# Transformer block with dilated attention, then two differential-attention layers with gated FFNs

A Trainium2 kernel in raw Bass, and a series of changes to it. Each change is traced through the code, then its result is given.

The kernel is raw Bass: each engine runs its own program and semaphores alone order them. SP streams weight triples into `raw[0..2]`, ACT and VectorE split each into `whi` and `wlo`, and PE multiplies from those, with `loaded` (32 per triple), `hi_done`, `lo_done` and `used` counting triples per slot. Attention runs as 16 units per pass, in which `scores`, `maxima`, `exps`, `turn_probs`, `read_pt`, `outputs` and `read_out` hand a unit on through rotating PSUM sets and `ebuf` buffers. A first block is followed by a hardware loop of two layers, each made of an FFN, attention and a second FFN. Each layer norm takes ALPHA times the residual plus its branch, held in `xres` divided by ALPHA, which is why `ln_eps` is `EPS2 / ALPHA ** 2`.

## The inputs

The reference program's inputs, by name, type and shape:

~~~text
x: float32 [1, 256, 1024]
positions: int32 [1, 256]
ln1_g: float32 [1, 1024]
w_in: float32 [1, 1024, 5120]
q_norm_a: float32 [1, 64]
k_norm_a: float32 [1, 64]
q_norm_b: float32 [1, 64]
k_norm_b: float32 [1, 64]
sinks: float32 [1, 8]
w_branch_a: float32 [1, 256, 1024]
w_branch_b: float32 [1, 512, 1024]
w_out: float32 [1, 1024, 1024]
ln2_g: float32 [1, 1024]
w_up: float32 [1, 1024, 4096]
w_down: float32 [1, 4096, 1024]
positions_2: int32 [1, 256]
w_in_2: float32 [2, 1024, 2304]
w_out_2: float32 [2, 1024, 1024]
diff_lambda_2: float32 [2, 4, 64]
diff_subln_g_2: float32 [2, 128]
swa_sink_2: float32 [2, 8]
ffn1_w_in_2: float32 [2, 1024, 5632]
ffn1_w_out_2: float32 [2, 2816, 1024]
ffn2_w_in_2: float32 [2, 1024, 5632]
ffn2_w_out_2: float32 [2, 2816, 1024]
ln_g_2: float32 [2, 3, 1024]
ln_b_2: float32 [2, 3, 1024]
~~~

## The kernel

This version passes the check below. Parts that the changes do not touch are left out, as marked.

~~~python
import math
from contextlib import ExitStack
import numpy as np
import concourse.bass as bass
from concourse import mybir
P = 128
TOK = 256
TT = TOK // P
DM = 1024
KD = DM // P
HD = 64
N1 = 5120
DIL_W = 768
DIL_G, DIL_SLOTS = 3, 4
V1, QB1, KB1, VB1, QKV1 = 2 * DIL_W, 3 * DIL_W, 3 * DIL_W + 512, 3 * DIL_W + 640, 3 * DIL_W + 768
OA_W = DIL_SLOTS * HD
FF1 = 4 * DM
N2 = 2304
DK2, DV2, SQ2, SK2, SV2 = 512, 1024, 1536, 2048, 2176
FF2 = 2816
LAYERS = 2
KV = 2
ALPHA = (2.0 * LAYERS) ** 0.25
EPS1, EPS2 = 1e-6, 1e-5
LAMBDA_INIT = [0.8 - 0.6 * math.exp(-0.3 * l) for l in range(LAYERS)]
SCALE = HD ** -0.5
NEG = -1e30
ROPE1, ROPE2 = 8, 32
ROPES = ROPE1 + ROPE2
INV_FREQ = [float(v) for v in np.concatenate([
    np.float32(500000.0) ** (-np.arange(0, 16, 2, dtype=np.float32) / np.float32(16)),
    np.float32(10000.0) ** (-np.arange(0, 64, 2, dtype=np.float32) / np.float32(64))]).astype(np.float32)]
TWO_PI = (6.28125, 1.9350051879882812e-3, 3.0199159819567528e-7)
ROUND = 1.5 * 2.0 ** 23
PI_LOW = 3.1415925
SLOTS = 3
BW = 512
STRIP = (3, 3, 2)
# ... lines 39 to 41 left out
STEP_BLOCKS = (1, 1, 1, 1, 1, 1, 1, 1, 1, 1, 2, 2, 2, 2, 2, 2, 2, 0)
NORMS = ((24, 0), (24, 0), (10, QB1), (10, QB1))
MLP_S = FF1 // BW
FFN_H = BW // 2
FFN_S = FF2 // FFN_H
PROJ2 = ((0, BW), (DK2, BW), (SQ2, BW), (SK2, 2 * KV * HD), (DV2, BW))
S2 = len(PROJ2)
T_BRANCH = S1
T_WOUT1 = T_BRANCH + 1
T_MLP = T_WOUT1 + 2
T_LAYER = T_MLP + 2 * MLP_S
L_PROJ = FFN_S
L_WOUT = L_PROJ + S2
L_FFN2 = L_WOUT + 2
L_TRIPLES = L_FFN2 + FFN_S
UNITS = 16
# ... lines 58 to 64 left out
ALU = mybir.AluOpType
ACT = mybir.ActivationFunctionType
AX = mybir.AxisListType
def build(nc, x, positions, ln1_g, w_in, q_norm_a, k_norm_a, q_norm_b, k_norm_b, sinks, w_branch_a,
# ... lines 69 to 85 left out
    with ctx:
        def sb(name, shape, dt=F32):
            return ctx.enter_context(nc.sbuf_tensor(name, shape, dt))
        def sem(name):
            return ctx.enter_context(nc.semaphore(name))
# ... lines 91 to 153 left out
        ps = ctx.enter_context(nc.psum_tensor("ps", [P, 8, BW], F32))
# ... lines 155 to 204 left out
        def mlp_up(s):
            return T_MLP if isinstance(s, int) and s == 0 else T_MLP + 2 * s - 1
        def dil_unit(u):
            return u // TT, u % TT
        def pair_unit(u):
            return (u - UNITS // 2) // TT, u % TT
        def masked_rows(first, u):
            if first and u < UNITS // 2:
                w = (u % TT + 1) * P
                return [[(g * w, w, g) for g in range(DIL_G)]]
            w = (u % TT + 1) * P if first else TOK
            kind = 3 if first else 4 + u % TT
            return [[(r * w, w, kind)] for r in range(KV)]
        def mask_of(kind, w):
            return mask[:, kind, TOK - w:TOK]
        def load(sp, slot, t, dst, src, inc=32):
            if not isinstance(t, int) or t > 0:
                sp.wait_ge(lo_done[slot], t)
            sp.dma_start(dst, src).then_inc(loaded[slot], inc)
        def load_strip(sp, t, w, col, width):
            k = 0
            for j, n in enumerate(STRIP):
                load(sp, j, t, raw[j][:, 0:n, 0:width], w[:, k:k + n, ds(col, width)])
                k += n
        def load_ffn_in(sp, t, w, l, s):
            for j in range(2):
                load(sp, j, t, raw[j][:, :, FFN_H:BW], w[l, :, 4 * j:4 * j + 4, ds(s * FFN_H + FF2, FFN_H)], 16)
                sp.dma_start(raw[j][:, :, 0:FFN_H], w[l, :, 4 * j:4 * j + 4, ds(s * FFN_H, FFN_H)]).then_inc(loaded[j], 16)
        def load_ffn_out(sp, t, w, l, s):
            load(sp, 2, t, raw[2][:, :, :].rearrange("p (k h) n -> p k (h n)", h=2), w[l, s, :, :, :])
        def load_down(sp, t, s):
            k = 0
            for j, n in enumerate((2, 1, 1)):
                load(sp, j, t, raw[j][:, 0:2 * n, :].rearrange("p (k h) n -> p k (h n)", h=2),
                     w_down_r[s, :, k:k + n, :])
                k += n
        def load_ln(sp, l, j):
            n = XT1 * (l + 1) + (0, 1, 3)[j]
            sp.wait_ge(xt_src, 2 * n + 2)
            sp.dma_start(ln_g[:, :], ln_g_2[l, j, :].partition_broadcast(P)).then_inc(g_loaded, 16)
            sp.dma_start(ln_b[:, :], ln_b_2[l, j, :].partition_broadcast(P)).then_inc(g_loaded, 16)
        def load_ffn(sp, t, f, l):
            wi, wo = ffn_in_r[f], ffn_out_r[f]
            load_ffn_in(sp, t + 1, wi, l, 1)
            load_ffn_out(sp, t, wo, l, 0)
            load_ffn_in(sp, t + 2, wi, l, 2)
            load_ffn_out(sp, t + 1, wo, l, 1)
            load_ln(sp, l, 2 * f)
            with sp.Fori(3, FFN_S) as s:
                load_ffn_in(sp, t + s, wi, l, s)
                load_ffn_out(sp, t + s - 1, wo, l, s - 1)
        def load_strip2(sp, t, l, j, slots):
            col, width = PROJ2[j]
            for q in slots:
                k = sum(STRIP[:q])
                load(sp, q, t, raw[q][:, 0:STRIP[q], 0:width], w_in2_r[l, :, k:k + STRIP[q], col:col + width])
        block = ctx.enter_context(nc.Block())
        @block.sync
        def _(sp):
            for t in range(TT):
                sp.dma_start(xres[:, t, :], x_r[:, t, :]).then_inc(x_loaded, 16)
            sp.dma_start(ln_g[:, :], ln1_g[0, :].partition_broadcast(P)).then_inc(g_loaded, 16)
            load_strip(sp, 0, w_in_r, 0, BW)
            with sp.Fori(1, S1) as s:
                load_strip(sp, s, w_in_r, s * BW, BW)
            load(sp, 0, T_BRANCH, raw[0][:, :, :].rearrange("p (k h) n -> p k (h n)", h=2), wa_r[:, 0:2, :])
            for j in (1, 2):
                load(sp, j, T_BRANCH, raw[j][:, :, :].rearrange("p (k h) n -> p k (h n)", h=2),
                     wb_r[:, 2 * j - 2:2 * j, :])
            for s in range(2):
# ... lines 275 to 281 left out
            load_down(sp, T_LAYER - 1, MLP_S - 1)
            load_ffn_in(sp, T_LAYER, ffn_in_r[0], 0, 0)
            with sp.Fori(0, LAYERS) as l:
                t = T_LAYER + L_TRIPLES * l
                load_ffn(sp, t, 0, l)
                load_strip2(sp, t + L_PROJ, l, 0, (0, 1))
                load_ffn_out(sp, t + FFN_S - 1, ffn_out_r[0], l, FFN_S - 1)
                load_strip2(sp, t + L_PROJ, l, 0, (2,))
                for j in range(1, S2):
                    load_strip2(sp, t + L_PROJ + j, l, j, (0, 1, 2))
                load_ln(sp, l, 1)
                for s in range(2):
                    load_strip(sp, t + L_WOUT + s, w_out2_r[l], s * BW, BW)
                load_ffn_in(sp, t + L_FFN2, ffn_in_r[1], l, 0)
                load_ffn(sp, t + L_FFN2, 1, l)
                load_ffn_in(sp, t + L_TRIPLES, ffn_in_r[0], LAYERS - 1, 0)
                load_ffn_out(sp, t + L_FFN2 + FFN_S - 1, ffn_out_r[1], l, FFN_S - 1)
            for t in range(TT):
                sp.wait_ge(xt_src, 2 * (XT1 + XT1 * LAYERS) + t + 1)
                sp.dma_start(out_r[:, t, :], xres[:, t, :]).then_inc(stored, 16)
            sp.wait_ge(stored, 16 * TT)
        def rsqrt(pool, dst, src, scale, eps, done):
            pool.tensor_scalar(dst, src, scale, eps, ALU.mult, ALU.add)
            pool.drain()
            pool.tensor_tensor(dst, dst, half[:, 0:dst.shape[-1]], ALU.pow).then_inc(done, 1)
        def norm_pool(pool, q):
            for t in range(TT):
                pool.wait_ge(var_ready, 2 * q + t + 1)
                pool.tensor_tensor(lrs[:, t:t + 1], mv[:, t, 1:2], ln_eps[:, :], ALU.add)
                pool.drain()
                pool.tensor_tensor(lrs[:, t:t + 1], lrs[:, t:t + 1], half[:, 0:1], ALU.pow).then_inc(lrs_ready, 1)
            for t in range(TT):
                pool.wait_ge(ln_scaled, 2 * q + t + 1)
                pool.tensor_tensor(xres[:, t, :], xres[:, t, :], ln_b[:, :], ALU.add).then_inc(xt_src, 1)
        def rms_pool(pool, i):
            for t in range(TT):
                pool.wait_ge(rms_sum, 2 * i + t + 1)
                rsqrt(pool, lrs[:, t:t + 1], mv[:, t, 1:2], 1.0 / DM, EPS1, rms_rstd)
        @block.gpsimd
        def _(pool):
            pool.memset(half[:, :], -0.5)
            pool.memset(ln_eps[:, :], EPS2 / ALPHA ** 2)
            pool.memset(per_head[:, :], 1.0 / (2 * HD))
            pool.memset(ident[:, :], 0.0)
# ... lines 326 to 331 left out
            for j, g in enumerate((q_norm_a, k_norm_a, q_norm_b, k_norm_b)):
                pool.dma_start(gain[:, j, :], g[0, :].partition_broadcast(P)).then_inc(const_loaded, 16)
            pool.dma_start(sink1[:, :], sinks[0, :].partition_broadcast(P)).then_inc(const_loaded, 16)
            pool.dma_start(sink2[:, :, :], swa_sink_2.partition_broadcast(P)).then_inc(const_loaded, 16)
            pool.dma_start(subg[:, :, :], diff_subln_g_2.partition_broadcast(P)).then_inc(const_loaded, 16)
# ... lines 337 to 347 left out
            for kind, least in ((0, 0), (5, 0), (3, 1)):
                pool.affine_select(out=mask[:, kind, 0:P], in_=mask[:, kind, 0:P], compare_op=ALU.is_ge,
                                   fill=NEG, base=-least, pattern=[[1, P]], channel_multiplier=-1)
            pool.drain().then_inc(mask_pool, 1)
            for i, (heads, _) in enumerate(NORMS):
                pool.wait_ge(head_ss, i + 1)
                rsqrt(pool, rstd[:, 0:heads], ssum[:, 0:heads], 1.0 / HD, EPS1, head_rstd)
            for s in range(S1_GATES, S1):
                pool.wait_ge(proj_out, 2 * s + 2)
                g = gates[:, :, (s - S1_GATES) * BW:(s - S1_GATES + 1) * BW]
                pool.tensor_scalar(g, g, 0.5, 0.5, ALU.mult, ALU.add).then_inc(gate_half, 1)
            rms_pool(pool, 1)
            with pool.Fori(0, LAYERS) as l:
# ... lines 361 to 373 left out
        def split_hi(act, slot, t, n, width=BW):
            act.wait_ge(loaded[slot], 32 * (t + 1))
            if not isinstance(t, int) or t > 0:
                act.wait_ge(used[slot], t)
            act.activation(whi[slot][:, 0:n, 0:width], raw[slot][:, 0:n, 0:width], ACT.Copy).then_inc(hi_done[slot], 1)
        def split_lo(dve, slot, t, n, width=BW):
            dve.wait_ge(hi_done[slot], t + 1)
            dve.tensor_tensor(wlo[slot][:, 0:n, 0:width], raw[slot][:, 0:n, 0:width],
                              whi[slot][:, 0:n, 0:width].bitcast(F32), ALU.subtract).then_inc(lo_done[slot], 1)
        def split_round(split, eng, t, width=BW, after=(3, 3), after_width=BW):
            split(eng, 2, t, STRIP[2], width)
            split(eng, 0, t + 1, after[0], after_width)
            split(eng, 1, t + 1, after[1], after_width)
        def gate_plan():
            blocks, at = [], 0
            for n in STEP_BLOCKS:
                blocks.append(range(at, at + n))
                at += n
            assert at == (S1 - S1_SOLID) * KD
            step_of = {b: i for i, r in enumerate(blocks) for b in r}
            ends = [step_of[s * KD + sum(STRIP[:j + 1]) - 1] for s in range(S1 - S1_SOLID) for j in range(SLOTS)]
            splits = {0: [(2, S1_SOLID, STRIP[2])]}
            for c in range(3, len(ends) + 3):
                s, j = S1_SOLID + c // 3, c % 3
                splits.setdefault(ends[c - 3] + 1, []).append((j, s, STRIP[j] if s < S1 else 4))
            reads = {ends[3 * s + 2] + 1: S1_SOLID + s for s in range(S1 - S1_SOLID)}
            return blocks, splits, reads
        def xt_act(act, n, tiles=KD):
            for t in range(TT):
                for b in range(2):
                    m = min(4, tiles - 4 * b)
                    act.wait_ge(xt_tr, 4 * n + 2 * t + b + 1)
                    act.activation(xt_hi[:, 4 * b:4 * b + m, t * P:(t + 1) * P],
                                   ps[:, 2 * t + b, 0:m * P].rearrange("p (k n) -> p k n", k=m),
                                   ACT.Copy).then_inc(xt_hi_done, 1)
        def paired(ap, heads):
            return ap.rearrange("p (g r d) -> p r g d", r=KV, d=HD)[:, heads // 4]
        def read_strip(act, done, parts, banks, func=ACT.Copy, scale=1.0):
            act.wait_ge(used[2], done)
            for t in range(TT):
# ... lines 414 to 430 left out
        def read_gate(act, s):
            c = (s - S1_GATES) * BW
            read_strip(act, s + 1, [(0, BW, lambda t: gates[:, t, c:c + BW])], (0, 1), ACT.Tanh, 0.5)
        def read_proj2(act, t, j):
            col, width = PROJ2[j]
            if col == SQ2:
                parts = [(4 * r * HD, 4 * HD, lambda i, r=r: paired(proj[:, i, col:col + width], 4 * r)) for r in range(KV)]
            else:
                parts = [(0, width, lambda i: proj[:, i, col:col + width])]
            read_strip(act, t + L_PROJ + j + 1, parts, (2 * (j % 2), 2 * (j % 2) + 1))
        def read_qk(act, base, events, bank0, tiles, banks):
            for e in events:
                m = min(2, tiles - 2 * e)
                act.wait_ge(qk_tr, base + e + 1)
                act.activation(qkt[:, 2 * e:2 * e + m, :],
                               ps[:, bank0 + e % banks, 0:m * TOK].rearrange("p (k n) -> p k n", k=m),
                               ACT.Copy).then_inc(qk_out, 1)
        def set_of(first, u):
            b = 2 + 2 * (u % 2) if first else 2 * (u % 3)
            return ps[:, b:b + 2, :].rearrange("p b n -> p (b n)")
        def width_of(first, u):
            if first and u < UNITS // 2:
                return DIL_G * P * (u % TT + 1)
            if first:
                return KV * P * (u % TT + 1)
            return TOK if u < UNITS // 2 else KV * TOK
        def exps(act, first, base, u):
            act.wait_ge(top_ready, base + u + 1)
            i = u % 4
            e = ebuf[u % 3]
            if u < UNITS // 2:
                if first:
                    w = width_of(first, u)
                    act.activation(e[:, 0:w], e[:, 0:w], ACT.Exp, bias=ntop[:, i, 0:1],
                                   accum_out=den[:, i, 0:1]).then_inc(e_ready, 1)
                    return
                for r in range(2):
                    o = act.activation(e[:, r * TOK:(r + 1) * TOK], set_of(first, u)[:, r * BW:r * BW + TOK],
                                       ACT.Exp, bias=ntop[:, i, r:r + 1], scale=SCALE, accum_out=den[:, i, r:r + 1])
                o.then_inc(e_ready, 1)
                return
            w = width_of(first, u) // KV
            for r in range(KV):
                act.activation(e[:, r * w:(r + 1) * w], e[:, r * w:(r + 1) * w], ACT.Exp,
                               bias=ntop[:, i, r:r + 1], accum_out=den[:, i, r:r + 1])
            act.activation(esink[:, i, :], dsink[:, i, :], ACT.Exp).then_inc(e_ready, 1)
        def read_pt(act, first, base, u):
            w = width_of(first, u)
            act.wait_ge(pt_ready, base + u + 1)
            if u >= 2:
                act.wait_ge(o_ready, base + u - 1)
            act.activation(ptb[u % 2][:, 0:w], set_of(first, u)[:, 0:w], ACT.Copy).then_inc(pt_out, 1)
        def head_square(act, i):
            heads, col = NORMS[i]
            if i > 0:
                act.wait_ge(head_ss, i)
            act.drain()
            act.activation(square[:, 0:heads * HD], proj[:, i % 2, col:col + heads * HD], ACT.Square).then_inc(head_sq, 1)
        def rms_act(act, i):
            for t in range(TT):
                act.activation(normed[:, t, :], xres[:, t, :], ACT.Square,
                               accum_out=mv[:, t, 1:2]).then_inc(rms_sum, 1)
        def hidden_act(act, g, done, par, ffn):
            act.wait_ge(used[1 if ffn else 2], done)
            w = FFN_H if ffn else BW
            for t in range(TT):
                o = act.activation(hid_a[:, t, 0:w], ps[:, 2 * par + t, 0:w], ACT.Silu if ffn else ACT.Relu)
            o.then_inc(hid_act, 1)
        def ht_act(act, g, par, ffn):
            act.wait_ge(hid_tr, g + 1)
            k = (FFN_H if ffn else BW) // P
            src = ps[:, 2 * par:2 * par + k // 2, :].rearrange("p b n -> p (b n)")
            act.activation(ht_hi[:, 0:k, :].rearrange("p k n -> p (k n)"), src, ACT.Copy).then_inc(ht_hi_done, 1)
        def ffn_act(act, t, g, after):
            def step(s, par, n=(4, 4)):
                hidden_act(act, g + s - 1, t + s, 1 - par, True)
                split_hi(act, 2, t + s - 1, 4)
                ht_act(act, g + s - 1, 1 - par, True)
                split_hi(act, 0, t + s + 1, n[0])
                split_hi(act, 1, t + s + 1, n[1])
# ... lines 511 to 580 left out
            def step(s, par, after=(3, 3)):
                hidden_act(act, s - 1, mlp_up(s - 1) + 1, 1 - par, False)
                mlp_split(split_hi, act, T_MLP, s, lambda: ht_act(act, s - 1, 1 - par, False), after)
# ... lines 584 to 622 left out
        def xt_dve(dve, n, tiles=KD):
            for t in range(TT):
                for b in range(2):
                    m = min(4, tiles - 4 * b)
                    ks, tok = slice(4 * b, 4 * b + m), slice(t * P, (t + 1) * P)
                    dve.wait_ge(xt_hi_done, 4 * n + 2 * t + b + 1)
                    dve.tensor_tensor(xt_lo[:, ks, tok], ps[:, 2 * t + b, 0:m * P].rearrange("p (k n) -> p k n", k=m),
                                      xt_hi[:, ks, tok].bitcast(F32), ALU.subtract).then_inc(xt_lo_done, 1)
        def maxima(dve, first, base, u):
            if u >= 3:
                dve.wait_ge(pt_ready, base + u - 2)
            dve.wait_ge(s_ready, base + u + 1)
            i = u % 4
            e, s = ebuf[u % 3], set_of(first, u)
            g = (u - UNITS // 2) // TT
            if u >= UNITS // 2:
                dve.tensor_copy(dsink[:, i, :], (sink1 if first else sinkc)[:, g:8:4])
            if u < UNITS // 2:
                if first:
                    w = width_of(first, u)
                    n = w // DIL_G
                    dve.tensor_tensor_reduce(e[:, 0:w].rearrange("p (g n) -> p g n", g=DIL_G),
                                             s[:, 0:w].rearrange("p (g n) -> p g n", g=DIL_G),
                                             mask[:, 0:DIL_G, TOK - n:TOK], SCALE, -3e38, ALU.add, ALU.max, top[:, i, 0:1])
                    dve.drain()
                    dve.tensor_scalar(ntop[:, i, 0:1], top[:, i, 0:1], -1.0, None, ALU.mult).then_inc(top_ready, 1)
                    return
                dve.tensor_reduce(top[:, i, :], s.rearrange("p (r n) -> p r n", r=2)[:, :, 0:TOK], AX.X, ALU.max)
                dve.drain()
                dve.tensor_scalar(ntop[:, i, :], top[:, i, :], -SCALE, None, ALU.mult).then_inc(top_ready, 1)
                return
            w = width_of(first, u) // KV
            kind = 3 if first else 4 + u % TT
            for r in range(KV):
                dve.tensor_tensor_reduce(e[:, r * w:(r + 1) * w], s[:, r * BW:r * BW + w], mask[:, kind, TOK - w:TOK],
                                         SCALE, -3e38, ALU.add, ALU.max, top[:, i, r:r + 1])
            dve.drain()
            dve.tensor_tensor(top[:, i, :], top[:, i, :], dsink[:, i, :], ALU.max)
            dve.drain()
            dve.tensor_tensor(dsink[:, i, :], dsink[:, i, :], top[:, i, :], ALU.subtract)
            dve.tensor_scalar(ntop[:, i, :], top[:, i, :], -1.0, None, ALU.mult).then_inc(top_ready, 1)
        def reciprocals(dve, first, base, u, layer):
            dve.wait_ge(e_ready, base + u + 1)
            i = u % 4
            if first and u < UNITS // 2:
                dve.reciprocal(rden[:, i, 0:1], den[:, i, 0:1])
                return
            if u >= UNITS // 2:
                dve.tensor_tensor(den[:, i, :], den[:, i, :], esink[:, i, :], ALU.add)
                dve.drain()
                dve.reciprocal(rden[:, i, :], den[:, i, :])
                return
            e = ebuf[u % 3]
            dve.reciprocal(rden[:, i, :], den[:, i, :])
            dve.drain()
            dve.tensor_tensor(rden[:, i, 1:2], rden[:, i, 1:2], lamc[:, :], ALU.mult)
            dve.drain()
            dve.tensor_scalar(e[:, TOK:2 * TOK], e[:, TOK:2 * TOK], rden[:, i, 1:2], None, ALU.mult)
            dve.drain()
            dve.scalar_tensor_tensor(e[:, 0:TOK], e[:, 0:TOK], rden[:, i, 0:1], e[:, TOK:2 * TOK],
                                     ALU.mult, ALU.subtract).then_inc(a_ready, 1)
        def read_out(dve, first, base, u):
            dve.wait_ge(o_ready, base + u + 1)
            o, qt = ps[:, 6 + u % 2, :], u % TT
            if not first and u < UNITS // 2:
                h = u // TT
                dve.tensor_copy(heads_out[:, qt, h * 2 * HD:(h + 1) * 2 * HD], o[:, 0:2 * HD]).then_inc(o_out, 1)
                return
            if u < UNITS // 2:
                cols = [u // TT * HD]
            else:
                g = (u - UNITS // 2) // TT
                cols = [(OA_W if first else BW) + (4 * r + g) * HD for r in range(KV)]
            for r, c in enumerate(cols):
                m = dve.tensor_scalar(heads_out[:, qt, c:c + HD], o[:, r * HD:(r + 1) * HD],
                                      rden[:, u % 4, r:r + 1], None, ALU.mult)
            m.then_inc(o_out, 1)
        def sum_squares(dve, i):
            heads = NORMS[i][0]
            dve.wait_ge(head_sq, i + 1)
            dve.tensor_reduce(ssum[:, 0:heads], square[:, 0:heads * HD].rearrange("p (h d) -> p h d", d=HD),
                              AX.X, ALU.add).then_inc(head_ss, 1)
        def rotate(dve, x1, x2, cos, sin, t1, t2, t3, t4):
            dve.tensor_tensor(t1, x1, cos, ALU.mult)
# ... lines 707 to 712 left out
        def norm_heads(dve, i):
            heads, col = NORMS[i]
            t = i % 2
            v = proj[:, t, col:col + heads * HD].rearrange("p (h d) -> p h d", d=HD)
            dve.wait_ge(head_rstd, i + 1)
            dve.tensor_tensor(v, v, rstd[:, 0:heads].unsqueeze(2).to_broadcast([P, heads, HD]), ALU.mult)
            dve.drain()
            if i < 2:
                g = v.rearrange("p (g h) d -> p g h d", g=2)
                dve.tensor_tensor(g, g, gain[:, 0:2, :].unsqueeze(2).to_broadcast([P, 2, 12, HD]), ALU.mult)
            else:
                dve.tensor_tensor(v[:, 0:8, :], v[:, 0:8, :], gain[:, 2:3, :].to_broadcast([P, 8, HD]), ALU.mult)
                dve.tensor_tensor(v[:, 8:10, :], v[:, 8:10, :], gain[:, 3:4, :].to_broadcast([P, 2, HD]), ALU.mult)
            dve.drain()
            if i == 0:
                dve.wait_ge(trig_ready, 1)
            tmp = [rope[:, j, 0:heads * ROPE1].rearrange("p (h d) -> p h d", d=ROPE1) for j in range(4)]
            c, s = (z[:, t:t + 1, 0:ROPE1].to_broadcast([P, heads, ROPE1]) for z in (cosb, sinb))
            rotate(dve, v[:, :, 0:ROPE1], v[:, :, ROPE1:2 * ROPE1], c, s, *tmp).then_inc(roped, 1)
# ... lines 732 to 744 left out
        def rms_dve(dve, i):
            dve.wait_ge(g_loaded, 16 * (i + 1))
            for t in range(TT):
                dve.wait_ge(rms_rstd, 2 * i + t + 1)
                dve.tensor_scalar(normed[:, t, :], xres[:, t, :], lrs[:, t:t + 1], None, ALU.mult)
                dve.drain()
                dve.tensor_tensor(normed[:, t, :], normed[:, t, :], ln_g[:, :], ALU.mult).then_inc(xt_src, 1)
        def hidden_dve(dve, g, par, ffn):
            dve.wait_ge(hid_act, g + 1)
            w = FFN_H if ffn else BW
            for t in range(TT):
                other = ps[:, 2 * par + t, w:2 * w] if ffn else hid_a[:, t, 0:w]
                o = dve.tensor_tensor(hid_b[:, t, 0:w], hid_a[:, t, 0:w], other, ALU.mult)
            o.then_inc(hid_ready, 1)
        def ht_dve(dve, g, par, ffn):
            dve.wait_ge(ht_hi_done, g + 1)
            k = (FFN_H if ffn else BW) // P
            src = ps[:, 2 * par:2 * par + k // 2, :].rearrange("p b n -> p (b n)")
            dve.tensor_tensor(ht_lo[:, 0:k, :].rearrange("p k n -> p (k n)"), src,
                              ht_hi[:, 0:k, :].bitcast(F32).rearrange("p k n -> p (k n)"),
                              ALU.subtract).then_inc(ht_lo_done, 1)
        def ffn_dve(dve, t, g, after):
            def step(s, par, n=(4, 4)):
                hidden_dve(dve, g + s - 1, 1 - par, True)
                split_lo(dve, 2, t + s - 1, 4)
                ht_dve(dve, g + s - 1, 1 - par, True)
                split_lo(dve, 0, t + s + 1, n[0])
                split_lo(dve, 1, t + s + 1, n[1])
# ... lines 773 to 778 left out
                step(s + 1, 0)
            step(FFN_S - 2, 1)
            step(FFN_S - 1, 0, after)
            hidden_dve(dve, g + FFN_S - 1, 0, True)
            ht_dve(dve, g + FFN_S - 1, 0, True)
            split_lo(dve, 2, t + FFN_S - 1, 4)
        def norm_dve(dve, q, done, ffn):
            if not ffn:
                for h in range(2):
                    dve.wait_ge(used[2], done - 1 + h)
                    for t in range(TT):
                        xs = xres[:, t, h * BW:(h + 1) * BW]
                        dve.scalar_tensor_tensor(xs, ps[:, 2 * h + t, :], 1.0 / ALPHA, xs, ALU.mult, ALU.add)
            else:
                dve.wait_ge(used[2], done)
            for t in range(TT):
                if ffn:
                    dve.scalar_tensor_tensor(xres[:, t, :], ps[:, 4 + 2 * t:6 + 2 * t, :].rearrange("p b n -> p (b n)"),
                                             0.5 / ALPHA, xres[:, t, :], ALU.mult, ALU.add)
                dve.drain()
                for h in range(2):
                    dve.bn_stats(stats[:, t, h, :], xres[:, t, h * BW:(h + 1) * BW])
                dve.drain()
                dve.bn_aggr(mv[:, t, :], stats[:, t, :, :].rearrange("p h n -> p (h n)")).then_inc(var_ready, 1)
            dve.wait_ge(g_loaded, 32 * (q + 2))
            for t in range(TT):
                dve.wait_ge(lrs_ready, 2 * q + t + 1)
                dve.tensor_scalar(xres[:, t, :], xres[:, t, :], mv[:, t, 0:1], lrs[:, t:t + 1], ALU.subtract, ALU.mult)
                dve.drain()
                dve.tensor_tensor(xres[:, t, :], xres[:, t, :], ln_g[:, :], ALU.mult).then_inc(ln_scaled, 1)
        def angles(dve):
            dve.wait_ge(consts_set, 1)
# ... lines 811 to 816 left out
            dve.drain()
            dve.tensor_scalar(turns[:, :, :], ang[:, :, :], 1.0 / (2 * math.pi), ROUND, ALU.mult, ALU.add)
            dve.drain()
            dve.tensor_scalar(turns[:, :, :], turns[:, :, :], ROUND, None, ALU.subtract)
            for c in TWO_PI:
                dve.drain()
                dve.scalar_tensor_tensor(ang[:, :, :], turns[:, :, :], -c, ang[:, :, :], ALU.mult, ALU.add)
            dve.drain()
            dve.tensor_scalar(ang[:, :, :], ang[:, :, :], PI_LOW, -PI_LOW, ALU.min, ALU.max)
            dve.drain()
            dve.scalar_tensor_tensor(part[:, :, :], ang[:, :, :], -1.0, ang[:, :, :], ALU.mult, ALU.min)
            dve.drain()
            dve.tensor_scalar(part[:, :, :], part[:, :, :], math.pi / 2, None, ALU.add).then_inc(ang_ready, 1)
        def stride_masks(dve):
            for b, bits in enumerate((3, 15)):
# ... lines 832 to 838 left out
        def lambdas_sums(dve):
            dve.tensor_tensor(dprod[:, :, :, :], dlam[:, :, 0:4:2, :], dlam[:, :, 1:4:2, :], ALU.mult)
            dve.drain()
            dve.tensor_reduce(dsum[:, :, :], dprod[:, :, :, :], AX.X, ALU.add).then_inc(lam_sum, 1)
        def lambdas(dve):
            dve.wait_ge(lam_exp, 1)
            for l, init in enumerate(LAMBDA_INIT):
                dve.scalar_tensor_tensor(lam[:, l:l + 1], dexp[:, l, 0:1], init, dexp[:, l, 1:2], ALU.add, ALU.subtract)
                dve.tensor_scalar(subg[:, l, :], subg[:, l, :], 1.0 - init, None, ALU.mult)
        @block.vector
        def _(dve):
# ... lines 850 to 859 left out
                if s == 3:
                    lambdas(dve)
                    sum_squares(dve, 0)
                if s == 4:
                    norm_heads(dve, 0)
                    sum_squares(dve, 1)
                if s == 5:
                    norm_heads(dve, 1)
            sum_squares(dve, 2)
            norm_heads(dve, 2)
            sum_squares(dve, 3)
            _, splits, _ = gate_plan()
            dve.wait_ge(mask_pool, 1)
            for i in range(UNITS + 2):
                if i < UNITS:
                    maxima(dve, True, 0, i)
                if 1 <= i <= UNITS:
                    reciprocals(dve, True, 0, i - 1, None)
                if i >= 2:
                    if i == UNITS + 1:
                        dve.drain()
                    read_out(dve, True, 0, i - 2)
                if i == 2:
                    norm_heads(dve, 3)
                for j, s, n in splits.get(i, []):
# ... lines 885 to 892 left out
            for t in range(TT):
                dve.tensor_tensor(mixed[:, t, :], ps[:, 2 * t:2 * t + 2, :].rearrange("p b n -> p (b n)"),
                                  gates[:, t, 0:DM], ALU.mult)
            split_lo(dve, 0, T_WOUT1, 3)
            dve.wait_ge(used[2], T_BRANCH + 1)
            for t in range(TT):
                dve.tensor_tensor(mix_b[:, t, :], ps[:, 4 + 2 * t:6 + 2 * t, :].rearrange("p b n -> p (b n)"),
                                  gates[:, t, DM:2 * DM], ALU.mult)
                dve.drain()
                dve.tensor_tensor(mixed[:, t, :], mixed[:, t, :], mix_b[:, t, :], ALU.add).then_inc(xt_src, 1)
            split_lo(dve, 1, T_WOUT1, 3)
            xt_dve(dve, 2)
# ... lines 905 to 915 left out
            def step(s, par, after=(3, 3)):
                hidden_dve(dve, s - 1, 1 - par, False)
                mlp_split(split_lo, dve, T_MLP, s, lambda: ht_dve(dve, s - 1, 1 - par, False), after)
# ... lines 919 to 931 left out
            for t in range(TT):
                dve.tensor_tensor(xres[:, t, :], xres[:, t, :], ps[:, 4 + 2 * t:6 + 2 * t, :].rearrange("p b n -> p (b n)"),
                                  ALU.add).then_inc(xt_src, 1)
            with dve.Fori(0, LAYERS) as l:
                t, g, n, q = T_LAYER + L_TRIPLES * l, MLP_S + 2 * FFN_S * l, XT1 * (l + 1), 3 * l
                base = UNITS * (l + 1)
                dve.drain()
                dve.tensor_copy(lamc[:, :], lam[:, ds(l, 1)])
                dve.tensor_copy(sinkc[:, :], sink2[:, ds(l, 1), :])
                dve.tensor_copy(subgc[:, :], subg[:, ds(l, 1), :])
                xt_dve(dve, n)
                ffn_dve(dve, t, g, STRIP)
                norm_dve(dve, q, t + FFN_S, True)
                xt_dve(dve, n + 1)
                for j in range(S2):
                    if j > 0:
                        rotate_strip(dve, l, j - 1)
                    after = PROJ2[j + 1][1] if j + 1 < S2 else BW
                    split_round(split_lo, dve, t + L_PROJ + j, PROJ2[j][1], after_width=after)
                for i in range(UNITS + 2):
                    if i < UNITS:
                        maxima(dve, False, base, i)
                    if 1 <= i <= UNITS:
                        reciprocals(dve, False, base, i - 1, l)
                    if i >= 2:
                        if i == UNITS + 1:
                            dve.drain()
                        read_out(dve, False, base, i - 2)
                    if i == 4:
                        split_lo(dve, 2, t + L_WOUT, 2)
                    if i == UNITS // 2 + 3:
                        dve.wait_ge(dsq, l + 1)
                        dve.tensor_reduce(dss[:, :].rearrange("p (t h) -> p t h", t=TT),
                                          square[:, 0:TT * BW].rearrange("p (t h d) -> p t h d", t=TT, d=2 * HD),
                                          AX.X, ALU.add).then_inc(dsum_ready, 1)
                    if i == UNITS // 2 + 5:
                        dve.wait_ge(drs_ready, l + 1)
                        v = heads_out[:, :, 0:BW].rearrange("p t (h d) -> p t h d", d=2 * HD)
                        for k in range(TT):
# ... lines 971 to 983 left out
                ffn_dve(dve, t + L_FFN2, g + FFN_S, (4, 4))
                norm_dve(dve, q + 2, t + L_TRIPLES, True)
        def block_mm(pe, hi, lo, k, slot, b, banks, start, stop, width=BW):
            for t in range(TT):
                o, tok = ps[:, banks[t], 0:width], slice(t * P, (t + 1) * P)
                pe.matmul(o, hi[:, k, tok], whi[slot][:, b, 0:width], start=start, stop=False)
                pe.matmul(o, hi[:, k, tok], wlo[slot][:, b, 0:width], start=False, stop=False)
                m = pe.matmul(o, lo[:, k, tok], whi[slot][:, b, 0:width], start=False, stop=stop)
            return m
# ... lines 993 to 1000 left out
        def strip(pe, t, banks, width=BW, between=None, at=2):
            for k in range(KD):
                strip_block(pe, t, k, banks, width)
                if between is not None and k == at:
                    between()
        def pair(par):
            return (2 * par, 2 * par + 1)
        def xt_pe(pe, n, src, tiles=KD):
            for t in range(TT):
                pe.wait_ge(xt_src, 2 * n + t + 1)
                for b in range(2):
                    for i, k in enumerate(range(4 * b, min(4 * b + 4, tiles))):
                        m = pe.transpose(ps[:, 2 * t + b, i * P:(i + 1) * P], src[:, t, k * P:(k + 1) * P], ident[:, :])
                    m.then_inc(xt_tr, 1)
            pe.wait_ge(xt_lo_done, 4 * n + 4)
        def qk_pe(pe, base, events, bank0, banks, src, tiles):
            for e in events:
                if e >= banks:
                    pe.wait_ge(qk_out, base + e - banks + 1)
                for i in range(min(2, tiles - 2 * e)):
                    for t in range(TT):
                        m = pe.transpose(ps[:, bank0 + e % banks, (2 * i + t) * P:(2 * i + t + 1) * P],
                                         src(2 * e + i, t), ident[:, :])
                m.then_inc(qk_tr, 1)
        def qk_src1(tile, t):
            c = tile * P if tile < 12 else QB1 + (tile - 12) * P
            return proj[:, t, c:c + P]
        def qk_src2(tile, t):
            c = tile * P if tile < 8 else SQ2 + (tile - 8) * P
            return proj[:, t, c:c + P]
        def scores(pe, first, base, u):
            ns = 2 if first else 3
            if u >= ns:
                pe.wait_ge(pt_out, base + u - ns + 1)
            s, qt = set_of(first, u), u % TT
            n = P * (qt + 1) if first else TOK
            if u < UNITS // 2:
                h = u // TT
                if first:
                    parts = [(h % 2, 2 * g + h // 2, 6 + 2 * g + h // 2) for g in range(DIL_G)]
                else:
                    parts = [(c, h, 4 + h) for c in range(2)]
            else:
                g = (u - UNITS // 2) // TT
                parts = [(r, (12 if first else 8) + g, 16 if first else 12) for r in range(KV)]
            for i, (r, qtile, ktile) in enumerate(parts):
                rows = slice(r * HD, (r + 1) * HD)
                c = i * (n if len(parts) == DIL_G else BW)
                m = pe.matmul(s[:, c:c + n], qkt[rows, qtile, qt * P:(qt + 1) * P], qkt[rows, ktile, 0:n],
                              start=True, stop=True)
            m.then_inc(s_ready, 1)
        def turn_probs(pe, first, base, u, l):
            if not first and u < UNITS // 2:
                pe.wait_ge(a_ready, UNITS // 2 * l + u + 1)
            else:
                pe.wait_ge(e_ready, base + u + 1)
            s = set_of(first, u)
            for j in range(width_of(first, u) // P):
                m = pe.transpose(s[:, j * P:(j + 1) * P], ebuf[u % 3][:, j * P:(j + 1) * P], ident[:, :])
            m.then_inc(pt_ready, 1)
        def outputs(pe, first, base, u):
            pe.wait_ge(pt_out, base + u + 1)
            if u >= 2:
                pe.wait_ge(o_out, base + u - 1)
            o, pt, qt = ps[:, 6 + u % 2, :], ptb[u % 2], u % TT
            nk = qt + 1 if first else TT
            if u < UNITS // 2:
                h = u // TT
                if first:
                    rows = [(o[:, 0:HD], [(g * nk + k, proj[:, k, V1 + (4 * g + h) * HD:V1 + (4 * g + h + 1) * HD])
                                          for g in range(DIL_G) for k in range(nk)])]
                else:
                    rows = [(o[:, 0:2 * HD], [(k, proj[:, k, DV2 + h * 2 * HD:DV2 + (h + 1) * 2 * HD]) for k in range(nk)])]
            else:
                v = VB1 if first else SV2
# ... lines 1076 to 1081 left out
        def hid_tr_pe(pe, g, par, ffn):
            pe.wait_ge(hid_ready, g + 1)
            for k in range((FFN_H if ffn else BW) // P):
                for t in range(TT):
                    c = (k % 2 * TT + t) * P
                    m = pe.transpose(ps[:, 2 * par + k // 2, c:c + P], hid_b[:, t, k * P:(k + 1) * P], ident[:, :])
            m.then_inc(hid_tr, 1)
# ... lines 1089 to 1107 left out
        FFN_DOWN = ((2, (0, 1)),)
        MLP_DOWN = ((0, (0, 1)), (1, (2,)), (2, (3,)))
        def ffn_pe(pe, t, g):
            def step(s, par, first=False):
                ffn_in(pe, t + s, par, lambda: hid_tr_pe(pe, g + s - 1, 1 - par, True))
                down(pe, t + s - 1, FFN_DOWN, g + s - 1, first, False)
# ... lines 1114 to 1169 left out
            def step(s, par, first=False):
                strip(pe, mlp_up(s), pair(par), between=lambda: hid_tr_pe(pe, s - 1, 1 - par, False))
                down(pe, T_MLP + 2 * s, MLP_DOWN, s - 1, first, False)
# ... lines 1173 to 1186 left out
                def turn(events, heads):
                    pe.wait_ge(roped, 4 * (l + 1) + heads)
                    qk_pe(pe, qk, events, 4, 3, qk_src2, QK2_TILES)
# ... lines 1190 to 1212 left out
_INS = ['x', 'positions', 'ln1_g', 'w_in', 'q_norm_a', 'k_norm_a', 'q_norm_b', 'k_norm_b', 'sinks', 'w_branch_a',
# ... lines 1214 to 1216 left out
def kernel(**inputs):
# ... lines 1218 to 1221 left out
    for name in _INS:
        a = np.ascontiguousarray(inputs[name])
        arrays[f"in_{name}_dram"] = a
        args.append(nc.dram_tensor(f"in_{name}_dram", a.shape, mybir.dt.from_np(a.dtype), kind="ExternalInput").ap())
    args.append(nc.dram_tensor("out_0_dram", (1, TOK, DM), F32, kind="ExternalOutput").ap())
# ... lines 1227 to 1230 left out
~~~

## The check

Each version is built for the chip and then run in the instruction-level simulator with its race detector on. The run must end, and the outputs must be finite and agree with the reference within bounds. A version can fail by a data race (a PSUM bank conflict among them), a semaphore race, a deadlock, NaN or inf, wrong values, a read of memory that it has not written, or a refusal by the build. The simulator fills memory that was never written with NaN and refuses most reads of bytes that still belong to an earlier tile.

## Change 1, to the kernel above

~~~diff
--- before.py
+++ after.py
@@ -794,7 +794,7 @@
             for t in range(TT):
                 if ffn:
                     dve.scalar_tensor_tensor(xres[:, t, :], ps[:, 4 + 2 * t:6 + 2 * t, :].rearrange("p b n -> p (b n)"),
-                                             0.5 / ALPHA, xres[:, t, :], ALU.mult, ALU.add)
+                                             0.5, xres[:, t, :], ALU.mult, ALU.add)
                 dve.drain()
                 for h in range(2):
                     dve.bn_stats(stats[:, t, h, :], xres[:, t, h * BW:(h + 1) * BW])
@@ -869,7 +869,6 @@
             norm_heads(dve, 2)
             sum_squares(dve, 3)
             _, splits, _ = gate_plan()
-            dve.wait_ge(mask_pool, 1)
             for i in range(UNITS + 2):
                 if i < UNITS:
                     maxima(dve, True, 0, i)
~~~

The change scales the FFN output by 0.5 instead of 0.5 / ALPHA when norm_dve adds it to xres, and removes the wait on mask_pool ahead of the first attention loop. Two things are to be checked: whether xres still holds residual and branch in the reference's proportion before bn_stats, and whether the gpsimd writes to mask are ordered before maxima reads it.

`norm_dve` with `ffn` true adds the PSUM banks `ps[:, 4 + 2 * t:6 + 2 * t, :]` to `xres`, and `bn_stats` follows. `ALPHA` is `(2.0 * LAYERS) ** 0.25`, which is 1.414 for two layers. The sum to be normalised is ALPHA · x + 0.5 · f, carried divided by ALPHA; `ln_eps` holds `EPS2 / ALPHA ** 2` for that scale. The new line forms x + 0.5 · f, so f weighs 0.5 against x where 0.354 belongs. Normalising removes a common factor but not a ratio. Both FFN norms of both layers, four in all, therefore mix in 1.414 times too much branch.

On gpsimd, `pool.drain().then_inc(mask_pool, 1)` stands behind the `affine_select` calls, and the loop over `NORMS` comes after it. The third `rsqrt` there brings `head_rstd` to 3, behind that drain, which waits for the engine to go idle. VectorE passes `dve.wait_ge(head_rstd, i + 1)` in `norm_heads(dve, 2)` before its unit loop, so gpsimd's writes to `mask` are complete when `maxima` reads it. No race arises; the wrong mixture reaches the output.

Verdict: it gives wrong values.

Result: the version gave wrong values.

~~~text
output 0 (1, 256, 1024): relative error 7.890e-02 (under 2e-2 is asked for); farthest at (0, 11, 273): -0.1345769166946411 for -0.49627429246902466
~~~

## Change 2, to the kernel above

~~~diff
--- before.py
+++ after.py
@@ -465,7 +465,7 @@
                                    accum_out=den[:, i, 0:1]).then_inc(e_ready, 1)
                     return
                 for r in range(2):
-                    o = act.activation(e[:, r * TOK:(r + 1) * TOK], set_of(first, u)[:, r * BW:r * BW + TOK],
+                    o = act.activation(e[:, r * TOK:(r + 1) * TOK], set_of(first, u)[:, r * TOK:(r + 1) * TOK],
                                        ACT.Exp, bias=ntop[:, i, r:r + 1], scale=SCALE, accum_out=den[:, i, r:r + 1])
                 o.then_inc(e_ready, 1)
                 return
@@ -632,11 +632,9 @@
             if u >= 3:
                 dve.wait_ge(pt_ready, base + u - 2)
             dve.wait_ge(s_ready, base + u + 1)
+            dve.wait_ge(mask_pool, 1)
             i = u % 4
             e, s = ebuf[u % 3], set_of(first, u)
-            g = (u - UNITS // 2) // TT
-            if u >= UNITS // 2:
-                dve.tensor_copy(dsink[:, i, :], (sink1 if first else sinkc)[:, g:8:4])
             if u < UNITS // 2:
                 if first:
                     w = width_of(first, u)
@@ -647,7 +645,7 @@
                     dve.drain()
                     dve.tensor_scalar(ntop[:, i, 0:1], top[:, i, 0:1], -1.0, None, ALU.mult).then_inc(top_ready, 1)
                     return
-                dve.tensor_reduce(top[:, i, :], s.rearrange("p (r n) -> p r n", r=2)[:, :, 0:TOK], AX.X, ALU.max)
+                dve.tensor_reduce(top[:, i, :], s[:, 0:2 * TOK].rearrange("p (r n) -> p r n", r=2), AX.X, ALU.max)
                 dve.drain()
                 dve.tensor_scalar(ntop[:, i, :], top[:, i, :], -SCALE, None, ALU.mult).then_inc(top_ready, 1)
                 return
~~~

The change reads layer-loop differential scores as two adjacent TOK-wide blocks in exps and maxima, adds a mask_pool wait to maxima, and removes the copy of the sinks into dsink. Two things are to be checked: whether the columns read from set_of are those that scores writes, and whether dsink holds the unit's sinks when maxima takes it into top.

In the layer loop `scores` gives a differential unit two parts, with n = 256 and `c` equal to 0 and `BW`. It writes columns 0:256 and 512:768 of the set. `exps` and `maxima` now take the second map from 256:512, which `scores` does not write for that unit, so the second softmax would be wrong. That fault sits in the layer loop, behind the whole first attention pass.

In the first pass, units 0 to 7 return from `maxima` before any use of `dsink`. Unit 8 is the first to go on, with i = 8 % 4 = 0. The deleted `tensor_copy` was what put `sink1` into `dsink[:, i, :]`. What is left runs `dve.tensor_tensor(top[:, i, :], top[:, i, :], dsink[:, i, :], ALU.max)` first, and only later the subtract that writes `dsink`, itself reading it too. So unit 8 reads slot 0 of `dsink` before any sink has been put there.

The added `dve.wait_ge(mask_pool, 1)` supplies nothing to `dsink`. The read of unwritten memory is met in the first pass; a chip would compute with arbitrary sinks.

Verdict: it reads memory that it has not written, or goes out of bounds.

Result: the version read memory that it had not written, or went out of bounds.

~~~text
RuntimeError: Attempt to read data for sbuf tensor dsink (id: 55) accessed memory that's uninitialized
~~~

## Change 3, to the kernel above

~~~diff
--- before.py
+++ after.py
@@ -228,8 +228,9 @@
                 k += n
         def load_ffn_in(sp, t, w, l, s):
             for j in range(2):
-                load(sp, j, t, raw[j][:, :, FFN_H:BW], w[l, :, 4 * j:4 * j + 4, ds(s * FFN_H + FF2, FFN_H)], 16)
-                sp.dma_start(raw[j][:, :, 0:FFN_H], w[l, :, 4 * j:4 * j + 4, ds(s * FFN_H, FFN_H)]).then_inc(loaded[j], 16)
+                load(sp, j, t, raw[j][:, :, 0:FFN_H], w[l, :, 4 * j:4 * j + 4, ds(s * FFN_H, FFN_H)], 16)
+                sp.dma_start(raw[j][:, :, FFN_H:BW],
+                             w[l, :, 4 * j:4 * j + 4, ds(s * FFN_H + FF2, FFN_H)]).then_inc(loaded[j], 16)
         def load_ffn_out(sp, t, w, l, s):
             load(sp, 2, t, raw[2][:, :, :].rearrange("p (k h) n -> p k (h n)", h=2), w[l, s, :, :, :])
         def load_down(sp, t, s):
~~~

The change swaps the order in which load_ffn_in issues its two DMAs into raw[j], so that columns 0:FFN_H are loaded first, behind the wait. Two things are to be checked: whether the lo_done wait inside load precedes both writes to raw[j], and whether loaded[j] reaches the count split_hi awaits only after both halves have landed.

`load` issues `sp.wait_ge(lo_done[slot], t)` and then its `sp.dma_start`. The second `sp.dma_start` is the next instruction of the same SP sequencer, so it too is dispatched only after the wait; t is never below `T_LAYER`, so the wait is always emitted. `lo_done[j]` reaches t when `split_lo` has finished triples 0 to t - 1, and `split_lo` itself waits on `hi_done`. Both readers of `raw[j]` are then done with it. The halves 0:256 and 256:512 are disjoint and keep their source columns, s · 256 and s · 256 + 2816, so the Silu half and the multiplier half stay in place.

At that wait `loaded[j]` stands at 32 · t with nothing in flight, since the earlier splits waited for it. Each DMA adds 16, and `split_hi` waits for `32 * (t + 1)`. The Trainium skill, page "DMA: Bandwidth & Descriptors", says only the full 16 means that a DMA's data has landed. One finished half leaves the count short of `32 * (t + 1)`, and the next triple's DMAs wait for `lo_done` t + 1. Either completion order is therefore safe.

Verdict: it passes the check.

Result: the version passed the check.

## Change 4, to the kernel above

~~~diff
--- before.py
+++ after.py
@@ -954,8 +954,6 @@
                     if 1 <= i <= UNITS:
                         reciprocals(dve, False, base, i - 1, l)
                     if i >= 2:
-                        if i == UNITS + 1:
-                            dve.drain()
                         read_out(dve, False, base, i - 2)
                     if i == 4:
                         split_lo(dve, 2, t + L_WOUT, 2)
@@ -1029,7 +1027,7 @@
             c = tile * P if tile < 8 else SQ2 + (tile - 8) * P
             return proj[:, t, c:c + P]
         def scores(pe, first, base, u):
-            ns = 2 if first else 3
+            ns = 2 if first else 6
             if u >= ns:
                 pe.wait_ge(pt_out, base + u - ns + 1)
             s, qt = set_of(first, u), u % TT
@@ -1045,8 +1043,7 @@
                 parts = [(r, (12 if first else 8) + g, 16 if first else 12) for r in range(KV)]
             for i, (r, qtile, ktile) in enumerate(parts):
                 rows = slice(r * HD, (r + 1) * HD)
-                c = i * (n if len(parts) == DIL_G else BW)
-                m = pe.matmul(s[:, c:c + n], qkt[rows, qtile, qt * P:(qt + 1) * P], qkt[rows, ktile, 0:n],
+                m = pe.matmul(s[:, i * n:(i + 1) * n], qkt[rows, qtile, qt * P:(qt + 1) * P], qkt[rows, ktile, 0:n],
                               start=True, stop=True)
             m.then_inc(s_ready, 1)
         def turn_probs(pe, first, base, u, l):
~~~

The change packs each unit's score blocks at a stride of n, raises ns to 6 for the layer loop, and drops the drain before its last read_out. Two things are to be checked: whether maxima and exps read the columns that scores now writes, and whether the pt_out wait keeps scores from overwriting a PSUM set that read_pt has yet to read.

At u = 8 of the first pass qt is 0, n is 128, and `parts` has two entries, r = 0 and r = 1. `scores` now writes columns 0:128 and 128:256, while `maxima` reads `s[:, r * BW:r * BW + w]`, that is 0:128 and 512:640. The second head's block is missed. In the layer loop `set_of` rotates three sets, and `ns` = 6 makes the wait in `scores` name only unit u - 6, although unit u - 3 used the set last; but `outputs` for unit u - 3, issued on PE before `scores` for unit u, already waits for that unit's `pt_out`, so the set is not overwritten early. The dropped drain there leaves unit 15's `rden` unordered before `read_out`.

Another fault comes before all of these. `set_of` gives unit 8 b = 2, and 256 packed columns fit in bank 2 alone. The operands are `qkt` rows 0:64, then rows 64:128: two row tiles, each writing all 128 partitions. No wait stands between the two matmuls. The Trainium skill, page "PSUM — Partial Sum Buffer", says such writes into one bank and quadrant collide unless software orders them. Units 0 to 7 escape because their three parts share one r. `s_ready` rises only with the second matmul, so the collision precedes `maxima`.

Verdict: it fails with a data race.

Result: the version failed with a data race.

~~~text
PsumBankConflict: PSUM bank conflict (core 0): PE WRITE(ps) and the earlier PE WRITE(ps) both use PSUM bank 2, partitions 0-31, and nothing orders them: the earlier instruction is PE instruction #516 and engine PE is only synchronized with PE instructions through #515. PSUM collision: two Tensor Engine matmuls from different row tiles (stationary operands at SBUF partitions 0 and 64, tiling mode 64x128) write the same PSUM bank quadrant (partitions 0-127 and 0-127) without ordering. The PE array runs different row tiles of one tiling mode concurrently; on trn2 this is NRT error 1004 (PSUM_COLLISION) at 4 or more fp32 columns per matmul and silently wrong sums at 1-2 columns. Order the two with a semaphore wait, or put them on different banks. (neuron-cc's scheduler fences such pairs, in a pass concourse does not run; Tile serializes the accesses to each PSUM bank.)
[cut]
~~~

## Change 5, to the kernel above

~~~diff
--- before.py
+++ after.py
@@ -788,13 +788,13 @@
                     dve.wait_ge(used[2], done - 1 + h)
                     for t in range(TT):
                         xs = xres[:, t, h * BW:(h + 1) * BW]
-                        dve.scalar_tensor_tensor(xs, ps[:, 2 * h + t, :], 1.0 / ALPHA, xs, ALU.mult, ALU.add)
+                        dve.tensor_tensor(xs, xs, ps[:, 2 * h + t, :], ALU.add)
             else:
                 dve.wait_ge(used[2], done)
             for t in range(TT):
                 if ffn:
                     dve.scalar_tensor_tensor(xres[:, t, :], ps[:, 4 + 2 * t:6 + 2 * t, :].rearrange("p b n -> p (b n)"),
-                                             0.5 / ALPHA, xres[:, t, :], ALU.mult, ALU.add)
+                                             0.5, xres[:, t, :], ALU.mult, ALU.add)
                 dve.drain()
                 for h in range(2):
                     dve.bn_stats(stats[:, t, h, :], xres[:, t, h * BW:(h + 1) * BW])
~~~

The change adds the attention output to xres unscaled and the FFN output scaled by 0.5, dropping the 1 / ALPHA factor from both sums in norm_dve. Two things are to be checked: whether xres enters each sum with the weight relative to the branch that the reference gives it, and whether ln_eps, set to EPS2 / ALPHA ** 2, suits the variance of the new sum.

`ALPHA` is `(2.0 * LAYERS) ** 0.25`, or 1.414. A layer's norm has to act on ALPHA · x plus its branch, which `norm_dve` holds divided by ALPHA: x + a / 1.414 for attention and x + 0.354 · f for an FFN. The new lines form x + a and x + 0.5 · f. The mean and variance from `bn_stats` and `bn_aggr` cancel a factor shared by both terms, but here only the branch grew. Every branch weighs 1.414 times too much against `xres`, in three norms of each of two layers, and each normalised `xres` but the last feeds the next branch.

`ln_eps` is set to `EPS2 / ALPHA ** 2`, which is 1e-5 / 2 = 5e-6. That value fits a sum equal to the intended one divided by ALPHA, whose variance is half. The new sum is no multiple of the intended one, so the constant no longer belongs to it. It only adds 5e-6 to a variance and cannot restore the lost ratio. No buffer, wait or count changed, so nothing stops the run: the layers finish and the output holds wrong values.

Verdict: it gives wrong values.

Result: the version gave wrong values.

~~~text
output 0 (1, 256, 1024): relative error 2.011e-01 (under 2e-2 is asked for); farthest at (0, 98, 24): 0.2679988443851471 for 1.1299446821212769
~~~

## Change 6, on top of change 3

~~~diff
--- before.py
+++ after.py
@@ -295,7 +295,7 @@
                     load_strip(sp, t + L_WOUT + s, w_out2_r[l], s * BW, BW)
                 load_ffn_in(sp, t + L_FFN2, ffn_in_r[1], l, 0)
                 load_ffn(sp, t + L_FFN2, 1, l)
-                load_ffn_in(sp, t + L_TRIPLES, ffn_in_r[0], LAYERS - 1, 0)
+                load_ffn_in(sp, t + L_TRIPLES, ffn_in_r[0], LAYERS - 1 - l, 0)
                 load_ffn_out(sp, t + L_FFN2 + FFN_S - 1, ffn_out_r[1], l, FFN_S - 1)
             for t in range(TT):
                 sp.wait_ge(xt_src, 2 * (XT1 + XT1 * LAYERS) + t + 1)
~~~

The change makes the prefetch of ffn_in_r[0] at the end of each layer iteration index layer LAYERS - 1 - l instead of LAYERS - 1. Two things are to be checked: whether the prefetch in the first iteration brings the weights with which the next layer's first FFN starts, and whether the strip loaded in the last iteration reaches no matmul that contributes to the output.

`LAYERS` is 2, so `LAYERS - 1 - l` is 1 at l = 0 and 0 at l = 1, both valid layer indices. At l = 0 the prefetch brings chunk 0 of layer 1's `ffn_in_r[0]` as triple `t + L_TRIPLES`. The next iteration's t is exactly that triple, and its `load_ffn` begins with chunk 1 at `t + 1`. The next layer's first FFN therefore starts with its own weights.

At l = 1 the prefetch brings layer 0's chunk instead. `FFN_S` is 11, `L_FFN2` is 18 and `L_TRIPLES` is 29, so the second FFN's chunks 0 to 10 are triples t + 18 to t + 28. By the count in the `step` of `ffn_act`, its last hidden chunk waits on `used[1]` for t + 29, which covers triples through t + 28. The prefetched triple t + 29 is chunk 0 of an iteration l = 2, which `Fori(0, LAYERS)` never runs. It is split into `whi` and `wlo`, but no hidden chunk of the layers that run is taken from it. The DMAs, slots and increments stay the same in number, so every wait is met and `xres` is unaffected.

Verdict: it passes the check.

Result: the version passed the check.

## Change 7, to the kernel above

~~~diff
--- before.py
+++ after.py
@@ -632,11 +632,9 @@
             if u >= 3:
                 dve.wait_ge(pt_ready, base + u - 2)
             dve.wait_ge(s_ready, base + u + 1)
+            dve.nop()
             i = u % 4
             e, s = ebuf[u % 3], set_of(first, u)
-            g = (u - UNITS // 2) // TT
-            if u >= UNITS // 2:
-                dve.tensor_copy(dsink[:, i, :], (sink1 if first else sinkc)[:, g:8:4])
             if u < UNITS // 2:
                 if first:
                     w = width_of(first, u)
@@ -656,10 +654,12 @@
             for r in range(KV):
                 dve.tensor_tensor_reduce(e[:, r * w:(r + 1) * w], s[:, r * BW:r * BW + w], mask[:, kind, TOK - w:TOK],
                                          SCALE, -3e38, ALU.add, ALU.max, top[:, i, r:r + 1])
-            dve.drain()
-            dve.tensor_tensor(top[:, i, :], top[:, i, :], dsink[:, i, :], ALU.max)
-            dve.drain()
-            dve.tensor_tensor(dsink[:, i, :], dsink[:, i, :], top[:, i, :], ALU.subtract)
+            g = (u - UNITS // 2) // TT
+            sk = (sink1 if first else sinkc)[:, g:8:4]
+            dve.drain()
+            dve.tensor_tensor(top[:, i, :], top[:, i, :], sk, ALU.max)
+            dve.drain()
+            dve.tensor_tensor(dsink[:, i, :], sk, top[:, i, :], ALU.subtract)
             dve.tensor_scalar(ntop[:, i, :], top[:, i, :], -1.0, None, ALU.mult).then_inc(top_ready, 1)
         def reciprocals(dve, first, base, u, layer):
             dve.wait_ge(e_ready, base + u + 1)
~~~

The change drops the early copy of the sinks into dsink, lets maxima read sink1 or sinkc directly through sk, and adds a nop after the s_ready wait. Two things are to be checked: whether sink1 and sinkc are completely written before maxima reads sk, and whether dsink[:, i, :] holds sink minus top when exps reads it after top_ready.

`sinkc` is filled at the head of each layer iteration by `dve.tensor_copy(sinkc[:, :], sink2[:, ds(l, 1), :])`. `norm_dve` with its `dve.drain()` follows before any unit, and another drain stands right before the `ALU.max` that reads `sk`. `sink1` was read on VectorE by the removed copy, behind the same `s_ready` wait; the new reads stand later in that unit on the same queue, so the data is there. The slice `g:8:4` still picks heads g and g + 4. The `dve.nop()` touches no memory.

The max result reaches `top`, a drain follows, and the subtract writes sk minus `top` into `dsink[:, i, :]` without reading `dsink`. The `ntop` instruction behind it raises `top_ready`, in the same order as in the kernel above; the Trainium skill, page "PSUM — Partial Sum Buffer", gives VectorE a strict FIFO queue. `exps` waits for `base + u + 1` and applies Exp to `dsink` last. Reuse is safe too: slot u % 4 last served unit u - 4, while `maxima` waits until `pt_ready` covers unit u - 3. `turn_probs` for that unit needed `e_ready`, which `exps` raises after its read of `dsink`.

Verdict: it passes the check.

Result: the version passed the check.
